# A change to a kernel

A Trainium2 kernel in raw Bass. Each change is traced through the code before it is run; then its result is given, and at the end why.

## The inputs

From the reference program:

~~~python
D_MODEL = 1024
BATCH = 1
SEQ = 512
DEPTH = 2
CHUNK = 64
HEAD_DIM = 64
GROUP_WIDTH = D_MODEL // 4
N_HEADS = GROUP_WIDTH // HEAD_DIM
ROPE_THETA = 10000.0
NEG_INF = -1e30
A_PREV_CHUNKS = 8
REL_CLIP = 128
MLA_NOPE_DIM = HEAD_DIM
MLA_ROPE_DIM = HEAD_DIM // 2
MLA_V_DIM = HEAD_DIM
MLA_Q_RANK = 192
MLA_KV_RANK = 128
Q_BLOCK = 128
SWA_WINDOW = 128
SWA_PREV_CHUNKS = SWA_WINDOW // CHUNK
SWA_KV_HEADS = 2
MEM_LEN = 256
MEM_HEADS = 4
SPLIT_WIDTHS = (
    GROUP_WIDTH, GROUP_WIDTH, GROUP_WIDTH, GROUP_WIDTH,
    MLA_Q_RANK, MLA_KV_RANK, MLA_ROPE_DIM, GROUP_WIDTH,
    GROUP_WIDTH, SWA_KV_HEADS * HEAD_DIM, SWA_KV_HEADS * HEAD_DIM, GROUP_WIDTH,
    GROUP_WIDTH, GROUP_WIDTH,
)
PROJ_WIDTH = sum(SPLIT_WIDTHS)
MIX_WIDTH = D_MODEL
FOURIER_WIDTH = MIX_WIDTH // 2
N_HEADS_2 = (MIX_WIDTH - FOURIER_WIDTH) // HEAD_DIM
N_KV_HEADS = 2
KV_GROUP = N_HEADS_2 // N_KV_HEADS
WINDOW = 128
BLOCK = 128
D_FF = 2816
CONV_WIDTH = 3
EPS = 1e-6
def setup_inputs(seed=0):
    out = dict(first_inputs(seed))
    for name, value in second_inputs(seed + 1).items():
        if name != "x":
            out[name + "_2"] = value
    return out
def setup_inputs(seed=0):
    import zlib
    import numpy as np
    out = dict(_drawn_inputs(seed))
    spreads = {}
    factors = {'rel_bias': 5.623,
     'mla_q_norm': 8.0,
     'w_uq': 2.736,
     'mla_kv_norm': 8.0,
     'swa_sinks': 8.0,
     'norm1_2': 3.302,
     'b_fourier_2': 3.193,
     'q_norm_2': 7.105,
     'k_norm_2': 7.786,
     'sink_2': 8.0,
     'g_fourier_out_2': 6.106,
     'g_attn_out_2': 5.27,
     'norm2_2': 5.481,
     'conv_b_2': 5.363}
    for name, (base, spread) in spreads.items():
        noise = np.random.default_rng([zlib.crc32(name.encode()), seed]).standard_normal(out[name].shape)
        drawn = base * np.exp(spread * noise) if base else spread * noise
        out[name] = __import__('jax').numpy.asarray(drawn.astype(out[name].dtype))
    for name, factor in factors.items():
        out[name] = (out[name] * factor).astype(out[name].dtype)
    return out
~~~

## The kernel

This version passes the check below. Parts that the changes do not touch are left out, as marked.

~~~python
from contextlib import ExitStack
import numpy as np
import concourse.bass as bass
from concourse import mybir
ALU = mybir.AluOpType
ACT = mybir.ActivationFunctionType
AX = mybir.AxisListType
F32 = mybir.dt.float32
F32R = mybir.dt.float32r
I32 = mybir.dt.int32
P = 128
DEPTH = 2
TOK = 512
DM = 1024
KD = DM // P
TT = TOK // P
# ... lines 17 to 25 left out
RING = 4
# ... lines 27 to 43 left out
            c += nf + KD
    return segs
W_IN_TILES = ["ag0", "ag1", "bg0", "bg1", "cg0", "cg1", "mg0", "mg1", "bq0", "bq1", "bkv", "ck",
              "aq0", "aq1", "ak0", "ak1", "av0", "av1", "cq0", "cq1", "mq0", "mq1", "cv"]
def fourier_units(l):
# ... lines 49 to 57 stand in the diff
    def take(*names, banks=range(RING)):
        for name in names:
            b = banks[at[0] % len(banks)]
            plan[name] = (len(plan), b, uses[b])
            uses[b] += 1
            at[0] += 1
# ... lines 64 to 66 left out
    def interleave(items, units):
        n = 0
        for t in range(max(len(items) + 3, len(units))):
            if 2 <= t < len(items) + 2:
                take_on(2 + t % 2, items[t - 2])
            for name in units[t] if t < len(units) else []:
                take_on(n % 2, name)
                n += 1
    for l in range(DEPTH):
        take(("mk", l, 0), ("mk", l, 1), ("mv", l, 0), ("mv", l, 1))
    for l in range(DEPTH):
        take(*[("w", l, t) for t in W_IN_TILES[:22]])
        take(("lat_ms", l), ("w", l, "cv"), ("lat_q", l), ("lat_kv", l))
        take(*[("rot", l, t) for t in ("ck", "cq0", "cq1", "kr")])
        take(*[("tv", l, t) for t in ("av0", "av1", "cv")])
        take(*[("uk", l, h) for h in range(4)], *[("uv", l, t) for t in range(TT)])
        take(*[("uq", l, h) for h in range(4)], *[("rotq", l, h) for h in range(4)])
        take(*[("T", 64 * l + n) for n in range(64)])
        take(*[("wout", l, t) for t in range(KD)])
        take(("mean", l), ("mean_bc", l), ("var", l), ("ln_bc", l))
    for l in range(DEPTH):
        take(("q", l, 0), ("q", l, 1))
        take_on(4, ("ms", 2 * l))
# ... lines 90 to 99 stand in the diff
                take(("gate", l, f))
                if f == 1:
                    take_on(5, ("inv_bc", 2 * l + 1))
                take(("val", l, f))
                if f == 0:
                    take_on(4, ("ms", 2 * l + 1))
            take(*[("down", l, h, t) for t in range(KD)])
    return plan
def vector_columns():
    cols, at = {}, 0
    def add(name, n):
# ... lines 111 to 113 left out
    for name in ("invf64", "invf32", "eps5", "eps6", "eps6x64"):
        add(name, 1)
    for l in range(DEPTH):
        for name, n in (("gq", 2), ("gkv", 1), ("lng", KD), ("lnb", KD), ("sinkc", 4)):
            add((name, l), n)
# ... lines 119 to 129 left out
    for n, it in enumerate(out):
# ... lines 131 to 145 left out
    for n, it in enumerate(out):
        it["n"], it["o"] = 128 + 32 * l + n, 16 + 4 * l + n // 8
    return out
def build(nc, dram, out):
# ... lines 150 to 152 left out
    with ctx:
# ... lines 154 to 177 left out
        rot64 = place("rot64", [P, P], F32)
# ... lines 179 to 182 left out
        cos64 = place("cos64", [P, TOK], F32)
        sin64 = place("sin64", [P, TOK], F32)
# ... lines 185 to 193 left out
        stat = place("stat", [P, 8], F32)
        rtok = place("rtok", [P, 8], F32)
        head_inv = place("head_inv", [P, 5, TT, 2], F32)
# ... lines 197 to 214 left out
        mix_h = place("mix_h", [P, KD, TOK], F32R, union)
        mix_l = place("mix_l", [P, KD, TOK], F32R, union + 16384)
# ... lines 217 to 222 left out
        q2, k2, v2 = place1("q2", [P, 4, TOK]), place1("k2", [P, TOK]), place1("v2", [P, TT, P])
# ... lines 224 to 226 left out
        y_squares = [sq[:, 0, :], sq[:, 1, :], pj_sq[:, 0, :], pj_sq[:, 1, :]]
        ya_squares = [tmp[:, 1, :], tmp[:, 2, :], tmp[:, 3, :], probs[:, 0, :]]
        def head_sq(t):
            return (probs[:, 0, :], probs[:, 1, :], probs[:, 2, :], sq[:, 0, :], sq[:, 1, :])[t]
        def V(name, k=0, n=1, rows=slice(0, P)):
            c0 = vec_cols[name][0] + k
            return vec[rows, c0:c0 + n]
        banks = [ctx.enter_context(nc.psum_tensor(f"ring{i}", [P, 512], F32)) for i in range(RING)]
        s_bank = [ctx.enter_context(nc.psum_tensor(f"scores{i}", [P, 512], F32)) for i in range(2)]
        o_bank = [ctx.enter_context(nc.psum_tensor(f"outs{i}", [P, 512], F32)) for i in range(2)]
        banks += s_bank + o_bank
        sems = {}
        def S(name):
            if name not in sems:
                sems[name] = ctx.enter_context(nc.semaphore(name))
            return sems[name]
# ... lines 243 to 255 left out
        def bank(name):
            return banks[ring[name][1]]
        def wait_full(eng, name, i=None, per=0):
            v = ring[name][0] + 1
            eng.wait_ge(S("ring_full"), v if i is None else i * per + v)
        def freed(name):
            return S(f"ring_freed{ring[name][1]}")
        def wait_taken(eng, name, i=None, per=0):
            v = ring[name][2] + 1
            eng.wait_ge(freed(name), v if i is None else i * per + v)
        ITEMS = [items_block1(l) for l in range(DEPTH)] + [items_block2(l) for l in range(DEPTH)]
        def q_of(it):
            b, t, lo = it["branch"], it["pair"], 64 * it["par"]
# ... lines 269 to 272 left out
        def k_of(it, l):
            b, t, lo, cols = it["branch"], it["pair"], 64 * it["par"], slice(it["k0"] * P, (it["k0"] + it["nb"]) * P)
# ... lines 275 to 313 left out
        def _(pool):
            pool.wait_ge(S("one_row_set"), 1)
            def split(slot, chunk, row, use, width, kind, reuse):
# ... lines 317 to 319 left out
                nc.gpsimd.tensor_tensor(w_hi[:, slot, 0:width], w_stage[:, slot, 0:width], one_row[:, 0:1].to_broadcast([P, width]), ALU.mult).then_inc(S("w_hi_done"), 1)
                pool.wait_ge(S("w_hi_done"), chunk(1))
                nc.gpsimd.tensor_tensor(w_lo[:, slot, 0:width], w_stage[:, slot, 0:width],
                                        w_hi[:, slot, 0:width].bitcast(F32), ALU.subtract).then_inc(S("w_split"), 1)
            stream_loop(pool, split)
        @block.tensor
        def _(pe):
# ... lines 327 to 330 left out
            def mm(o, lhs, rhs, start, stop, last=False):
                ins = nc.tensor.matmul(o, lhs, rhs, start=start, stop=stop, skip_group_check=True)
                if last:
                    ins.then_inc(S("ring_full"), 1)
# ... lines 335 to 342 left out
            def acquire(name, i=None, per=0):
                v = ring[name][2]
                if v > 0:
                    pe.wait_ge(freed(name), v if i is None else i * per + v)
                return bank(name)
# ... lines 348 to 356 left out
            def attention(items, l, between=iter(())):
                N = len(items)
                for t in range(N + 3):
                    if t < N:
# ... lines 361 to 366 left out
                        nc.tensor.matmul(s_bank[n % 2][:, 0:it["nb"] * P], q_of(it), k_of(it, l),
                                         start=True, stop=True, skip_group_check=True).then_inc(S("scores_ready"), 1)
                    if 2 <= t < N + 2:
# ... lines 370 to 372 left out
                        o = acquire(("T", n))
                        for j in range(it["nb"]):
                            ins = nc.tensor.transpose(o[:, j * P:j * P + P], probs[:, n % 3, j * P:j * P + P], ident[:, :])
                        ins.then_inc(S("ring_full"), 1)
                    if t >= 3:
                        it = items[t - 3]
                        n = it["n"]
                        wait_taken(pe, ("T", n))
                        if (t - 3) % 8 == 0 and it["o"] >= 2:
                            pe.wait_ge(S("out_taken"), it["o"] - 1)
                        lo = 64 * it["par"]
                        o = o_bank[it["o"] % 2][lo:lo + 64, it["qt"] * P:it["qt"] * P + P]
                        for j in range(it["nb"]):
                            ins = nc.tensor.matmul(o, v_of(it, l, j), probs_t[:, n % 2, j * P:j * P + P],
                                                   start=(j == 0), stop=(j == it["nb"] - 1), skip_group_check=True)
                        ins.then_inc(S("pv_done"), 1)
                    next(between, None)
                for _ in between:
# ... lines 391 to 397 stand in the diff
                    for name in [("w", l, "mq1"), ("w", l, "mq0"), ("w", l, "ak1"), ("w", l, "ak0"), ("w", l, "aq1"), ("w", l, "aq0"),
                                 ("tv", l, "cv"), ("tv", l, "av0"), ("tv", l, "av1")] + [("uk", l, h) for h in range(4)] + \
                                [("uv", l, t) for t in range(TT)] + [("uq", l, h) for h in range(4)]:
                        wait_taken(pe, name)
            def mean(name, col, tiles, ready, first=True, last=True):
                o = acquire(name) if first else bank(name)
                for k, x in enumerate(tiles):
                    ready(k)
                    rows = x.shape[0]
                    for t in range(TT):
                        ins = nc.tensor.matmul(o[:, col + t:col + t + 1], x[:, t * P:t * P + P], ones[0:rows, 0:1],
                                               start=(first and k == 0 and t == 0), stop=(k == len(tiles) - 1), skip_group_check=True)
                if last:
                    ins.then_inc(S("ring_full"), 1)
            def spread(name, r, col):
                o = acquire(name)
                for t in range(TT):
                    ins = nc.tensor.matmul(o[:, t * P:t * P + P], r[:, col + t:col + t + 1].to_broadcast([P, P]), ident[:, :],
                                           start=True, stop=True, skip_group_check=True)
                ins.then_inc(S("ring_full"), 1)
            def after(name, first):
                return lambda k: pe.wait_ge(S(name), first + k + 1)
            def fourier(l, c0):
                for ch in range(2):
                    c = c0 + 3 + ch
                    begin_chunk(c)
# ... lines 424 to 430 stand in the diff
                               k == 0, k == KD - 1, k == KD - 1)
                        yield
                c = c0 + 5
                begin_chunk(c)
                for t in range(TT):
                    wait_taken(pe, ("u", l, t, 1))
                for f in range(4):
                    for cs in range(2):
                        o = acquire(("A", l, f, cs))
                        for t in range(TT):
# ... lines 441 to 447 stand in the diff
                for cs in range(2):
                    c = c0 + 6 + cs
                    begin_chunk(c)
                    for j in range(4):
                        o = acquire((("Pj", "Qj")[cs], l, j))
                        for f in range(4):
# ... lines 454 to 461 stand in the diff
                begin_chunk(c)
                pe.wait_ge(S("f_split"), 4 * (l + 1))
                for ot in range(4):
                    o = acquire(("y", l, ot))
# ... lines 466 to 468 left out
                    yield
            pe.wait_ge(S("mem_split"), KD)
            pe.wait_ge(S("const_loaded"), 16 * 8)
            for l in range(DEPTH):
                for half in range(2):
                    c = 2 * l + half
                    begin_chunk(c)
                    for t in range(2):
                        o = acquire((("mk", "mv")[half], l, t))
# ... lines 478 to 485 left out
            for l in range(DEPTH):
# ... lines 487 to 513 left out
                for name, src, tile in (("ck", kc[:, :], "ck"), ("cq0", qc[:, 0, :], "cq0"), ("cq1", qc[:, 1, :], "cq1")):
                    wait_taken(pe, ("w", l, tile))
                    o = acquire(("rot", l, name))
                    nc.tensor.matmul(o[:, :], rot64[:, :], src, start=True, stop=True, skip_group_check=True).then_inc(S("ring_full"), 1)
                o = acquire(("rot", l, "kr"))
                nc.tensor.matmul(o[64:96, :], rot32[64:96, :], raw[64:96, 1, :], start=True, stop=True,
                                 skip_group_check=True).then_inc(S("ring_full"), 1)
                for name, src in (("av0", qb[:, 0, :]), ("av1", qb[:, 1, :]), ("cv", qb[:, 2, :])):
# ... lines 522 to 525 left out
                    ins.then_inc(S("ring_full"), 1)
# ... lines 527 to 546 left out
                for h in range(4):
                    wait_taken(pe, ("uq", l, h))
                    o = acquire(("rotq", l, h))
                    nc.tensor.matmul(o[64:96, :], rot32[64:96, :], qb[64:96, h, :], start=True, stop=True,
                                     skip_group_check=True).then_inc(S("ring_full"), 1)
                attention(ITEMS[l], l)
                pe.wait_ge(S("mix_split"), KD * (l + 1))
# ... lines 554 to 565 left out
            for l in range(DEPTH):
                c0 = b2_chunk(l, 0)
                for t in range(4):
# ... lines 569 to 572 left out
                    if t == 1:
                        mean(("ms", 2 * l), 0, [g[:, 0, :]], after("sq_sum", (KD - 1) * (2 * l + 1) - 1))
                    if t == 2:
                        pe.wait_ge(S("norm_inv"), 2 * l + 1)
                        spread(("inv_bc", 2 * l), rtok, 0)
# ... lines 578 to 582 left out
                o = acquire(("tv2", l))
                for j in range(TT):
                    ins = nc.tensor.transpose(o[:, j * P:j * P + P], tmp[:, 3, j * P:j * P + P], ident[:, :])
                ins.then_inc(S("ring_full"), 1)
                o = acquire(("hms", l))
                pe.wait_ge(S("head_sq"), 5 * (l + 1))
                for t in range(5):
                    x = head_sq(t)
                    for j in range(TT):
# ... lines 592 to 601 stand in the diff
                    for h in range(2):
# ... lines 603 to 617 stand in the diff
                    for s in range(2):
                        begin_chunk(i * 2 + (c + s))
                        for t in range(2):
                            name = ("wo", l, 2 * s + t)
                            o = acquire(name, i, 1)
                            for k in range(KD):
                                if s + t == 0:
                                    pe.wait_ge(S("mix_split"), KD * (DEPTH + l) + k + 1)
                                r3(o[:, :], wtile(w_hi, (c + s) % 2, k, t), wtile(w_lo, (c + s) % 2, k, t), mix_h[:, k, :], mix_l[:, k, :],
                                   k == 0, k == KD - 1, k == KD - 1)
                c = c0 + 13
                for h, (f0, nf) in enumerate(HALVES):
                    first = 0
                    if h == 0:
# ... lines 632 to 635 left out
                        mean(("ms", 2 * l + 1), 0, [g[:, 0, :]], after("sq_sum", (KD - 1) * (2 * l + 2) - 1))
# ... lines 637 to 661 left out
        def _(act):
# ... lines 663 to 688 left out
            for l in range(DEPTH):
                for half in range(2):
                    for t in range(2):
                        name = (("mk", "mv")[half], l, t)
                        wait_full(act, name)
                        A((km, vm)[half][:, l, t, :], bank(name)[:, 0:MEM], ACT.Copy).then_inc(freed(name), 1)
            def attention(items, l, after_pair, between=iter(())):
                N = len(items)
                for t in range(N + 6):
                    if t < N:
                        it = items[t]
# ... lines 700 to 704 left out
                        A(probs[:, n % 3, 0:w], s_bank[n % 2][:, 0:w], ACT.Exp, bias=neg_max[:, n % 4:n % 4 + 1],
                          accum_out=row_sum[:, n % 4:n % 4 + 1]).then_inc(S("exp_done"), 1)
                    if 2 <= t < N + 2:
                        it = items[t - 2]
                        n = it["n"]
                        w = it["nb"] * P
                        wait_full(act, ("T", n))
# ... lines 712 to 721 stand in the diff
                act.wait_ge(S("out_taken"), it["o"] + 1)
                A(xh[:, it["tile"], :], g[:, it["tile"], :], ACT.Copy).then_inc(S("mix_hi"), 1)
            for l in range(DEPTH):
                def evac(name, dst, func=ACT.Copy, rows=slice(0, P), cols=slice(0, TOK), **kw):
                    wait_full(act, name)
                    A(dst, bank(name)[rows, cols], func, **kw).then_inc(freed(name), 1)
# ... lines 728 to 731 left out
                for k, (name, rows, sq_rows) in enumerate((("bq0", P, P), ("bq1", 96, 64), ("bkv", P, P))):
                    wait_full(act, w(name))
                    chain.step(A(raw[0:rows, k, :], bank(w(name))[0:rows, :], ACT.Copy))
                    A(tmp[0:sq_rows, k, :], bank(w(name))[0:sq_rows, :], ACT.Square).then_inc(freed(w(name)), 1)
                evac(w("ck"), kc[:, :])
                for t in range(2):
                    evac(w(f"aq{t}"), qa[:, t, :], scale=0.125)
# ... lines 739 to 753 left out
                for t in range(2):
                    name = ("tv", l, f"av{t}")
                    wait_full(act, name)
                    A(va[:, :, t * P:t * P + P], bank(name)[:, :].rearrange("p (j c) -> p j c", j=TT), ACT.Copy).then_inc(freed(name), 1)
                name = ("tv", l, "cv")
                wait_full(act, name)
                A(vc[:, :, :], bank(name)[:, :].rearrange("p (j c) -> p j c", j=TT), ACT.Copy).then_inc(freed(name), 1)
# ... lines 761 to 769 left out
                else:
                    act.wait_ge(S("rope_done"), 11 * DEPTH)
                    load(cos64[:, :], dram["cos_w"], "tables_loaded")
                    load(sin64[:, :], dram["sin_w"], "tables_loaded")
# ... lines 774 to 776 left out
                evac(("var", l), stat[:, 4:8], ACT.Sqrt, cols=slice(0, 4), bias=V("eps5"))
                for k in range(KD):
                    act.wait_ge(S("ln_scaled"), KD * l + k + 1)
                    chain.step(A(xt[:, k, :], xt[:, k, :], ACT.Identity, bias=V(("lnb", l), k)))
                    if l + 1 < DEPTH:
                        A(xh[:, k, :], xt[:, k, :], ACT.Copy).then_inc(S("x_hi"), 1)
                    else:
                        A(xh[:, k, :], xt[:, k, :], ACT.Copy, scale=V(("g1", 0), k)).then_inc(S("x_hi"), 1)
                if l + 1 == DEPTH:
# ... lines 786 to 794 stand in the diff
                    wait_full(act, name)
                    A(head_sq(t), bank(name)[:, :], ACT.Square).then_inc(S("head_sq"), 1)
                name = ("tv2", l)
                wait_full(act, name)
                A(v2[:, :, :], bank(name)[:, :].rearrange("p (j c) -> p j c", j=TT), ACT.Copy).then_inc(freed(name), 1)
                act.wait_ge(S("head_ms"), l + 1)
                chain.step(A(head_inv[:, 0:4, :, :], head_inv[:, 0:4, :, :], ACT.Sqrt, bias=V("eps6x64"), scale=64.0))
                A(head_inv[:, 4, :, :], head_inv[:, 4, :, :], ACT.Sqrt, bias=V("eps6")).then_inc(S("head_std"), 1)
# ... lines 803 to 809 stand in the diff
                            yield
                    for f in range(4):
                        for cs in range(2):
# ... lines 813 to 825 stand in the diff
                        yield
                    yield
                    yield
                    for ot in range(4):
                        name = ("y", l, ot)
                        wait_full(act, name)
                        A(g[:, ot, :], bank(name)[:, :], ACT.Identity, bias=V(("bf", l), ot)).then_inc(freed(name), 1)
                        wait_taken(act, name)
                        A(y_squares[ot], g[:, ot, :], ACT.Square).then_inc(S("y_sq"), 1)
                        yield
                def square_pair(it):
                    k = it["tile"]
# ... lines 838 to 845 stand in the diff
                def prepare_norm(names, gain, gl):
                    for k in range(KD):
                        wait_taken(act, names(k))
                        A(g[:, k, :], xt[:, k, :], ACT.Square).then_inc(S("norm_sq"), 1)
                        A(xh[:, k, :], xt[:, k, :], ACT.Copy, scale=V((gain, gl), k)).then_inc(S("x_hi"), 1)
                prepare_norm(lambda k: ("wo", l, k), "g2", l)
                norm_std(("ms", 2 * l + 1))
                for h, (f0, nf) in enumerate(HALVES):
                    def glu(i, first):
                        for s in range(2):
                            f = FT * l + f0 + first + s
                            for v, kind in enumerate(("gate", "val")):
                                wait_taken(act, (kind, l, f0 + first + s), i, 1)
                                A(g[:, 4 * s + 2 + v, :], g[:, 4 * s + v, :], ACT.Identity, bias=convw[:, l, i * 2 + (f0 + first + s), 4 * v + 3:4 * v + 4],
                                  scale=convw[:, l, i * 2 + (f0 + first + s), 4 * v + 1:4 * v + 2]).then_inc(S("tap_done"), 1)
# ... lines 861 to 878 left out
        def _(dve):
# ... lines 880 to 890 left out
            for k in range(KD):
                dve.wait_ge(S("mem_hi"), k + 1)
                v.tensor_tensor(mem_l[:, k, :], mem_f[:, k, :], mem_h[:, k, :].bitcast(F32), ALU.subtract).then_inc(S("mem_split"), 1)
            dve.wait_ge(S("x_loaded"), 16)
            for k in range(KD):
                dve.wait_ge(S("x_hi"), k + 1)
                v.tensor_tensor(xl[:, k, :], xt[:, k, :], xh[:, k, :].bitcast(F32), ALU.subtract).then_inc(S("x_split"), 1)
# ... lines 898 to 914 left out
            for l in range(DEPTH):
                v.tensor_scalar(nsink[:, 4 * l:4 * l + 4], V(("sinkc", l), 0, 4), -1.0, None, ALU.mult).then_inc(S("nsink_set"), 1)
            dve.wait_ge(S("sines"), 4)
            dve.wait_ge(S("one_row_set"), 1)
            def rope(name, x, rows, cosine, sine, outs, sem):
                wait_full(dve, name)
                t = (probs_t[:, 0, :] if sem == "rope_done" else tmp[:, 2, :])[rows, :]
                v.tensor_tensor(t, bank(name)[rows, :], sine[rows, :], ALU.mult).then_inc(freed(name), 1)
                step(v.tensor_tensor(x, x, cosine[rows, :], ALU.mult))
                wait_taken(dve, name)
                for dst in outs:
                    v.tensor_tensor(dst, x, t, ALU.add).then_inc(S(sem), 1)
            def attention(items, l, after_pair, between=iter(())):
                N = len(items)
                for t in range(N + 6):
                    if t < N:
# ... lines 931 to 934 left out
                        if b == "A":
                            near = min(nb, 2) * P
                            if nb > 2:
                                v.tensor_scalar(sb[:, 0:w - near], sb[:, 0:w - near], bias_r[:, it["h"], 255:256], None, ALU.add).then_inc(S("dve_far"), 1)
# ... lines 939 to 956 left out
                    if 1 <= t <= N:
# ... lines 958 to 960 left out
                        step(v.reciprocal(row_inv[:, n % 4:n % 4 + 1], row_sum[:, n % 4:n % 4 + 1]))
                        v.tensor_scalar(probs[:, n % 3, 0:w], probs[:, n % 3, 0:w], row_inv[:, n % 4:n % 4 + 1], None,
                                        ALU.mult).then_inc(S("probs_ready"), 1)
                    if t >= 4 and (t - 4) % 8 == 7:
                        it = items[t - 4]
                        dve.wait_ge(S("pv_done"), it["n"] + 1)
                        after_pair(it, 0)
                    if t >= 5 and (t - 5) % 8 == 7:
                        after_pair(items[t - 5], 1)
# ... lines 970 to 974 left out
            def gate_pair(it, part):
                tile = it["tile"]
                if part == 0:
                    v.tensor_tensor(g[:, tile, :], o_bank[it["o"] % 2][:, :], g[:, tile, :], ALU.mult).then_inc(S("out_taken"), 1)
# ... lines 979 to 987 stand in the diff
                    dve.wait_ge(S("sq_sum"), (KD - 1) * n + k - 1)
                v.tensor_tensor(g[:, 0, :], g[:, 0, :], g[:, k, :], ALU.add).then_inc(S("sq_sum"), 1)
            x_stage = [1]
            def x_lo(k, gain=None):
                dve.wait_ge(S("x_hi"), KD * x_stage[0] + k + 1)
                if gain is None:
                    ins = v.tensor_tensor(xl[:, k, :], xt[:, k, :], xh[:, k, :].bitcast(F32), ALU.subtract)
                else:
                    ins = v.scalar_tensor_tensor(out=xl[:, k, :], in0=xt[:, k, :], scalar=V(gain, k), in1=xh[:, k, :].bitcast(F32),
                                                 op0=ALU.mult, op1=ALU.subtract)
# ... lines 998 to 1000 left out
            for l in range(DEPTH):
                dve.wait_ge(S("bias_loaded"), 16 * (l + 1))
                for h in range(4):
                    step(v.tensor_tensor(bias_r[:, h, P - 1::-1], bias_r[:, h, P - 1::-1], mask_c[:, P:256], ALU.add))
                wait_taken(dve, ("lat_ms", l))
                v.reciprocal(rtok[:, :], stat[:, :]).then_inc(S("lat_inv"), 1)
                for j, rows, gain, name in ((2, P, V(("gkv", l)), "lat_kv"), (0, P, V(("gq", l)), "lat_q"),
# ... lines 1008 to 1013 left out
                    dve.sem_inc(S("lat_normed"), 1)
                    if j != 0:
                        dve.sem_inc(freed((name, l)), 1)
                for k, (j, rows) in enumerate(((2, P), (0, P), (1, 64))):
                    dve.wait_ge(S("lat_hi"), 3 * l + k + 1)
                    v.tensor_tensor(lat_l[0:rows, j, :], raw[0:rows, j, :], lat_h[0:rows, j, :].bitcast(F32), ALU.subtract).then_inc(S("lat_split"), 1)
                full = slice(0, P)
# ... lines 1021 to 1031 left out
                def centred_pair(k):
                    dve.wait_ge(S("centred_sq"), KD * l + k + 1)
                    v.tensor_tensor(g[:, k - 1, :], g[:, k - 1, :], g[:, k, :], ALU.add).then_inc(S("centred_sum"), 1)
                for k in range(KD):
                    wait_full(dve, ("wout", l, k))
                    v.scalar_tensor_tensor(out=xt[:, k, :], in0=xt[:, k, :], scalar=ALPHA, in1=bank(("wout", l, k))[:, :], op0=ALU.mult,
                                           op1=ALU.add).then_inc(freed(("wout", l, k)), 1)
                    if k >= 1:
# ... lines 1040 to 1043 left out
                        v.tensor_tensor(g[:, 0, :], xt[:, 0, :] if k == 1 else g[:, 0, :], xt[:, k, :], ALU.add).then_inc(S("res_sum"), 1)
                wait_full(dve, ("mean", l))
                step(v.tensor_copy(stat[:, 0:4], bank(("mean", l))[:, 0:4]))
                dve.sem_inc(freed(("mean", l)), 1)
                dve.sem_inc(S("mean_in"), 1)
                wait_full(dve, ("mean_bc", l))
                for k in range(KD):
                    wait_taken(dve, ("wout", l, k))
                    v.tensor_tensor(xt[:, k, :], xt[:, k, :], bank(("mean_bc", l))[:, :], ALU.subtract).then_inc(S("centred"), 1)
# ... lines 1053 to 1056 left out
                dve.sem_inc(freed(("mean_bc", l)), 1)
                wait_taken(dve, ("var", l))
                v.reciprocal(rtok[:, 0:4], stat[:, 4:8]).then_inc(S("ln_inv"), 1)
                wait_full(dve, ("ln_bc", l))
                for k in range(KD):
                    v.scalar_tensor_tensor(out=xt[:, k, :], in0=xt[:, k, :], scalar=V(("lng", l), k), in1=bank(("ln_bc", l))[:, :],
                                           op0=ALU.mult, op1=ALU.mult).then_inc(S("ln_scaled"), 1)
# ... lines 1064 to 1066 left out
                dve.sem_inc(freed(("ln_bc", l)), 1)
# ... lines 1068 to 1072 left out
            for l in range(DEPTH):
                def norm_inv(n):
                    wait_taken(dve, ("ms", n))
                    v.reciprocal(rtok[:, 0:4], stat[:, 0:4]).then_inc(S("norm_inv"), 1)
                    name = ("inv_bc", n)
# ... lines 1078 to 1097 stand in the diff
                    name = ("q", l, t) if t < 4 else ("k", l)
                    dve.wait_ge(S("head_sq"), 5 * l + t + 1)
                    v.scalar_tensor_tensor(out=q2[:, t, :] if t < 4 else k2[:, :], in0=bank(name)[:, :], scalar=V(("qn" if t < 4 else "kn", l)),
                                           in1=tmp[:, 0, :], op0=ALU.mult, op1=ALU.mult).then_inc(freed(name), 1)
                name = ("v", l)
                wait_full(dve, name)
                v.tensor_tensor(tmp[:, 3, :], bank(name)[:, :], tmp[:, 0, :], ALU.mult).then_inc(freed(name), 1)
                name = ("hms", l)
                wait_full(dve, name)
                step(v.tensor_tensor(rtok[:, 4:8], rtok[:, 0:4], rtok[:, 0:4], ALU.mult))
                inv2 = rtok[:, 4:8].unsqueeze(1).unsqueeze(3).to_broadcast([P, 5, TT, 2])
                v.tensor_tensor(head_inv[:, :, :, :], bank(name)[:, 0:40].rearrange("p (t j h) -> p t j h", t=5, j=TT), inv2,
# ... lines 1110 to 1131 stand in the diff
                            v.scalar_tensor_tensor(out=u_l[:, t, cols], in0=bank(name)[:, 0:256], scalar=rtok[:, t:t + 1],
                                                   in1=u_h[:, t, cols].bitcast(F32), op0=ALU.mult, op1=ALU.subtract).then_inc(freed(name), 1)
                            yield
                    for f in range(4):
                        for cs in range(2):
                            name = ("A", l, f, cs)
# ... lines 1138 to 1146 stand in the diff
                        wait_full(dve, name)
                        ft = sq[:, j % 2, :]
                        step(v.tensor_tensor(ft[:, 0:257], pj[:, j, 0:257], bank(name)[:, 0:257], ALU.subtract))
                        v.tensor_tensor(ft[:, 257:512], pj[:, j, 255:0:-1], bank(name)[:, 255:0:-1], ALU.add).then_inc(freed(name), 1)
                        wait_taken(dve, name)
                        dve.sem_inc(S("f_ready"), 1)
                        dve.wait_ge(S("f_hi"), 4 * l + j + 1)
# ... lines 1154 to 1168 stand in the diff
                    add_residual(("wo", l, k), k)
                    if k >= 2:
                        square_sum(2 * l + 1, k - 1)
                    if k >= 1:
# ... lines 1173 to 1176 left out
                for h, (f0, nf) in enumerate(HALVES):
                    def glu(i, first):
                        for s in range(2):
                            f = FT * l + f0 + first + s
                            for kind, c in (("gate", 0), ("val", 1)):
                                name = (kind, l, f0 + first + s)
                                wait_full(dve, name, i, 4)
                                v.tensor_tensor(g[:, 4 * s + c, :], bank(name)[:, :], tmp[:, 0, :], ALU.mult).then_inc(freed(name), 1)
                            for kind, c, sem in (("gate", 0, "gate_conv"), ("val", 1, "val_conv")):
# ... lines 1186 to 1189 left out
                                v.scalar_tensor_tensor(out=cc[:, 0:TOK - 1], in0=hh[:, 1:TOK], scalar=convw[:, l, i * 2 + (f0 + first + s), 4 * c + 2:4 * c + 3],
                                                       in1=cc[:, 0:TOK - 1], op0=ALU.mult, op1=ALU.add).then_inc(S(sem), 1)
                            dve.wait_ge(S("val_conv"), i * 2 + (f + 1))
                            dve.wait_ge(S("silu_done"), i * 2 + (f + 1))
                            v.tensor_tensor(g[:, 4 * s, :], g[:, 4 * s + 2, :], g[:, 4 * s + 3, :], ALU.mult).then_inc(S("prod_done"), 1)
                            dve.wait_ge(S("act_hi"), i * 2 + (f + 1))
                            v.tensor_tensor(act_l[:, i * 2 + (first + s), :], g[:, 4 * s, :], act_h[:, i * 2 + (first + s), :].bitcast(F32),
                                            ALU.subtract).then_inc(S("act_split"), 1)
# ... lines 1198 to 1220 left out
def head_cols(heads, first=0):
# ... lines 1222 to 1234 left out
        for name, first in (("aq", 0), ("ak", 256), ("av", 512), ("ag", 768), ("bg", 1376), ("mq", 2400), ("mg", 2656)):
            for t in range(2):
                cols[f"{name}{t}"] = w[:, first + t * P:first + t * P + P]
        for name, first in (("cq", 1632), ("cg", 2144)):
# ... lines 1239 to 1325 left out
        put(("gf", l), by_tile(x["g_fourier_out_2"][l]))
        put(("ga", l), by_tile(x["g_attn_out_2"][l][head_cols(w_order)]))
# ... lines 1328 to 1343 left out
~~~

## The check

Each version is built for the chip and then run in the instruction-level simulator with its race detector on. The run must end, and the outputs must be finite and agree with the reference within bounds. A version can fail by a data race, a semaphore race, a deadlock, NaN or inf, wrong values, a read of memory that it has not written, or a refusal by the build. The simulator fills memory that was never written with NaN and refuses most reads of bytes that still belong to an earlier tile.

## Change 1, to the kernel above

~~~diff
--- before.py
+++ after.py
@@ -49,9 +49,9 @@
     units = []
     for c in range(2):
         for t in range(TT):
-            units += [[], [("u", l, t, c)]]
-    units += [[("A", l, f, c) for c in range(2)] for f in range(4)]
-    units += [[("Pj", l, j), ("Pj", l, j + 1)] for j in (0, 2)] + [[("Qj", l, j)] for j in range(4)]
+            units += [[], [("u", l, t, c)]] if c == 0 else [[("u", l, t, c)]]
+    units += [[("A", l, f, c)] for f in range(4) for c in range(2)]
+    units += [[("Pj", l, j)] for j in range(4)] + [[("Qj", l, j)] for j in range(4)]
     return units + [[], []] + [[("y", l, o)] for o in range(4)]
 def ring_plan():
     plan, uses, at = {}, [0] * 8, [0]
@@ -90,10 +90,9 @@
         take(("q", l, 2))
         take_on(5, ("inv_bc", 2 * l))
         take(("q", l, 3), ("k", l), ("v", l))
-        take(("tv2", l), ("hms", l), *[("rq", l, t) for t in range(4)], ("k_bc", l), ("rq", l, 4))
+        take(("tv2", l), ("hms", l), *[("rq", l, t) for t in range(5)], ("k_bc", l))
         interleave([("T", 128 + 32 * l + n) for n in range(32)], fourier_units(l))
-        take(("yf_ms", l), ("yf_bc", l))
-        take(("ya_ms", l), ("ya_bc", l))
+        take(("mix_ms", l), ("yf_bc", l), ("ya_bc", l))
         take(*[("wo", l, t) for t in range(KD)])
         for h, (f0, nf) in enumerate(HALVES):
             for f in range(f0, f0 + nf):
@@ -391,7 +390,7 @@
                     pass
             def operands_ready(it, l):
                 if it["branch"] == "W":
-                    pe.wait_ge(S("rope2_done"), 5 * l + 5)
+                    wait_taken(pe, ("k_bc", l))
                     wait_taken(pe, ("tv2", l))
                 else:
                     pe.wait_ge(S("rope_done"), 11 * l + 11)
@@ -424,7 +423,7 @@
                     for t in range(TT):
                         o = acquire(("u", l, t, ch))
                         for k in range(KD):
-                            if k == KD // 2:
+                            if ch == 0 and k == KD // 2:
                                 yield
                             r3(o[:, 0:256], xh[:, k, t * P:t * P + P], xl[:, k, t * P:t * P + P],
                                w_hi[:, c % 2, k * 256:k * 256 + 256], w_lo[:, c % 2, k * 256:k * 256 + 256],
@@ -441,7 +440,7 @@
                             w = slice(t * 2 * SEQF + cs * SEQF, t * 2 * SEQF + cs * SEQF + SEQF)
                             r3(o[:, 0:SEQF], u_h[:, t, f * P:f * P + P], u_l[:, t, f * P:f * P + P], w_hi[:, c % 2, w], w_lo[:, c % 2, w],
                                t == 0, t == TT - 1, t == TT - 1)
-                    yield
+                        yield
                 for f in (2, 3):
                     for cs in range(2):
                         wait_taken(pe, ("A", l, f, cs))
@@ -454,8 +453,7 @@
                             w = slice(f * TOK + j * P, f * TOK + j * P + P)
                             r3(o[:, 0:SEQF], w_hi[:, c % 2, w], w_lo[:, c % 2, w], a_h[:, f, cs * SEQF:cs * SEQF + SEQF],
                                a_l[:, f, cs * SEQF:cs * SEQF + SEQF], f == 0, f == 3, f == 3)
-                        if cs == 1 or j % 2 == 1:
-                            yield
+                        yield
                 yield
                 yield
                 c = c0 + 8
@@ -592,10 +590,10 @@
                         ins = nc.tensor.matmul(o[:, 8 * t + 2 * j:8 * t + 2 * j + 2], x[:, j * P:j * P + P], head_ones[:, 0:P:HD],
                                                start=(t == 0 and j == 0), stop=True, skip_group_check=True)
                 ins.then_inc(S("ring_full"), 1)
-                for t in range(4):
-                    wait_taken(pe, ("q", l, t))
+                for t in range(5):
+                    wait_taken(pe, ("q", l, t) if t < 4 else ("k", l))
                     o = acquire(("rq", l, t))
-                    nc.tensor.matmul(o[:, :], rot64[:, :], q2[:, t, :], start=True, stop=True, skip_group_check=True).then_inc(S("ring_full"), 1)
+                    nc.tensor.matmul(o[:, :], rot64[:, :], q2[:, t, :] if t < 4 else k2[:, :], start=True, stop=True, skip_group_check=True).then_inc(S("ring_full"), 1)
                 pe.wait_ge(S("head_inv"), l + 1)
                 o = acquire(("k_bc", l))
                 for j in range(TT):
@@ -603,15 +601,11 @@
                         ins = nc.tensor.matmul(o[h * HD:h * HD + HD, j * P:j * P + P], head_inv[:, 4, j, h:h + 1].to_broadcast([P, HD]),
                                                ident[:, :], start=True, stop=True, skip_group_check=True)
                 ins.then_inc(S("ring_full"), 1)
-                wait_taken(pe, ("k_bc", l))
-                o = acquire(("rq", l, 4))
-                nc.tensor.matmul(o[:, :], rot64[:, :], k2[:, :], start=True, stop=True, skip_group_check=True).then_inc(S("ring_full"), 1)
                 attention(ITEMS[DEPTH + l], l, fourier(l, c0))
-                mean(("yf_ms", l), 0, y_squares[0:3:2], after("y_sum", 2 * l))
-                pe.wait_ge(S("yf_inv"), l + 1)
-                spread(("yf_bc", l), rtok, 4)
-                mean(("ya_ms", l), 0, ya_squares[0:3:2], after("ya_sum", 2 * l))
-                pe.wait_ge(S("ya_inv"), l + 1)
+                mean(("mix_ms", l), 0, y_squares[0:1], after("y_sum", 3 * l + 2), last=False)
+                mean(("mix_ms", l), 4, ya_squares[0:1], after("ya_sum", 3 * l + 2), first=False)
+                pe.wait_ge(S("mix_inv"), l + 1)
+                spread(("yf_bc", l), rtok, 0)
                 spread(("ya_bc", l), rtok, 4)
                 c = c0 + 9
                 with pe.Fori(0, 2) as i:
@@ -712,10 +706,10 @@
                         if t >= 4:
                             act.wait_ge(S("pv_done"), n - 1)
                         A(probs_t[:, n % 2, 0:w], bank(("T", n))[:, 0:w], ACT.Copy).then_inc(freed(("T", n)), 1)
+                    if t >= 5 and (t - 5) % 8 == 7:
+                        after_pair(items[t - 5])
                     if t >= 1:
                         next(between, None)
-                    if t >= 5 and (t - 5) % 8 == 7:
-                        after_pair(items[t - 5])
                 for _ in between:
                     pass
             def split_pair(it):
@@ -786,9 +780,9 @@
                     for k in range(KD):
                         A(g[:, k, :], xt[:, k, :], ACT.Square).then_inc(S("norm_sq"), 1)
             for l in range(DEPTH):
-                def norm_std(name):
+                def norm_std(name, n=4, scale=1.0):
                     wait_full(act, name)
-                    A(stat[:, 0:4], bank(name)[:, 0:4], ACT.Sqrt, bias=V("eps6"), scale=2.0 if name[0] in ("yf_ms", "ya_ms") else 1.0).then_inc(freed(name), 1)
+                    A(stat[:, 0:n], bank(name)[:, 0:n], ACT.Sqrt, bias=V("eps6"), scale=scale).then_inc(freed(name), 1)
                 norm_std(("ms", 2 * l))
                 for t in range(5):
                     name = ("q", l, t) if t < 4 else ("k", l)
@@ -803,7 +797,8 @@
                 def fourier():
                     for ch in range(2):
                         for t in range(TT):
-                            yield
+                            if ch == 0:
+                                yield
                             name = ("u", l, t, ch)
                             wait_full(act, name)
                             A(u_h[:, t, ch * 256:ch * 256 + 256], bank(name)[:, 0:256], ACT.Copy, scale=rtok[:, t:t + 1]).then_inc(S("u_hi"), 1)
@@ -813,13 +808,12 @@
                             name = ("A", l, f, cs)
                             wait_full(act, name)
                             A(a_h[:, f, cs * SEQF:cs * SEQF + SEQF], bank(name)[:, 0:SEQF], ACT.Copy).then_inc(S("a_hi"), 1)
-                        yield
+                            yield
                     for j in range(4):
                         name = ("Pj", l, j)
                         wait_full(act, name)
                         A(pj[:, j, :], bank(name)[:, 0:SEQF], ACT.Copy).then_inc(freed(name), 1)
-                        if j % 2 == 1:
-                            yield
+                        yield
                     for j in range(4):
                         act.wait_ge(S("f_ready"), 4 * l + j + 1)
                         A(f_h[:, j, :], sq[:, j % 2, :], ACT.Copy).then_inc(S("f_hi"), 1)
@@ -838,8 +832,7 @@
                     act.wait_ge(S("out_taken"), it["o"] + 1)
                     A(ya_squares[k], g[:, 4 + k, :], ACT.Square).then_inc(S("ya_sq"), 1)
                 attention(ITEMS[DEPTH + l], l, square_pair, fourier())
-                norm_std(("yf_ms", l))
-                norm_std(("ya_ms", l))
+                norm_std(("mix_ms", l), 8, 2.0)
                 for k in range(KD):
                     act.wait_ge(S("mix_normed"), KD * l + k + 1)
                     A(mix_h[:, k, :], g[:, k, :], ACT.Copy).then_inc(S("mix_hi"), 1)
@@ -979,9 +972,6 @@
                 else:
                     dve.wait_ge(S("mix_hi"), it["o"] + 1)
                     v.tensor_tensor(xl[:, tile, :], g[:, tile, :], xh[:, tile, :].bitcast(F32), ALU.subtract).then_inc(S("mix_split"), 1)
-            def take_pair(it, part):
-                if part == 0:
-                    v.tensor_copy(g[:, 4 + it["tile"], :], o_bank[it["o"] % 2][:, :]).then_inc(S("out_taken"), 1)
             def square_sum(n, k):
                 dve.wait_ge(S("norm_sq"), KD * n + k + 1)
                 if k >= 2:
@@ -1078,20 +1068,19 @@
                     wait_full(dve, name)
                     v.tensor_copy(tmp[:, 0, :], bank(name)[:, :]).then_inc(freed(name), 1)
                     wait_taken(dve, name)
-                def square_pairs(name, squares):
-                    for k in (0, 2):
-                        dve.wait_ge(S(f"{name}_sq"), 4 * l + k + 2)
-                        v.tensor_tensor(squares[k], squares[k], squares[k + 1], ALU.add).then_inc(S(f"{name}_sum"), 1)
-                def branch_norm(name, gain, first):
-                    wait_taken(dve, (f"{name}_ms", l))
-                    v.reciprocal(rtok[:, 4:8], stat[:, 0:4]).then_inc(S(f"{name}_inv"), 1)
-                    bc = (f"{name}_bc", l)
+                def sum_squares(name, squares, k):
+                    dve.wait_ge(S(f"{name}_sq"), 4 * l + k + 1)
+                    if k >= 2:
+                        dve.wait_ge(S(f"{name}_sum"), 3 * l + k - 1)
+                    v.tensor_tensor(squares[0], squares[0], squares[k], ALU.add).then_inc(S(f"{name}_sum"), 1)
+                def branch_norm(k):
+                    bc = ("yf_bc" if k < 4 else "ya_bc", l)
                     wait_full(dve, bc)
-                    for k in range(4):
-                        v.scalar_tensor_tensor(out=g[:, first + k, :], in0=g[:, first + k, :], scalar=V(gain, k), in1=bank(bc)[:, :],
-                                               op0=ALU.mult, op1=ALU.mult).then_inc(S("mix_normed"), 1)
-                    dve.wait_ge(S("mix_normed"), KD * l + first + 4)
-                    dve.sem_inc(freed(bc), 1)
+                    v.scalar_tensor_tensor(out=g[:, k, :], in0=g[:, k, :], scalar=V(("gf" if k < 4 else "ga", l), k % 4), in1=bank(bc)[:, :],
+                                           op0=ALU.mult, op1=ALU.mult).then_inc(S("mix_normed"), 1)
+                def mix_lo(k):
+                    dve.wait_ge(S("mix_hi"), KD * (DEPTH + l) + k + 1)
+                    v.tensor_tensor(mix_l[:, k, :], g[:, k, :], mix_h[:, k, :].bitcast(F32), ALU.subtract).then_inc(S("mix_split"), 1)
                 norm_inv(2 * l)
                 dve.wait_ge(S("tables_loaded"), 32)
                 for t in range(5):
@@ -1110,22 +1099,24 @@
                                 ALU.mult).then_inc(freed(name), 1)
                 wait_taken(dve, name)
                 dve.sem_inc(S("head_ms"), 1)
-                dve.wait_ge(S("head_std"), l + 1)
-                v.reciprocal(head_inv[:, :, :, :], head_inv[:, :, :, :]).then_inc(S("head_inv"), 1)
-                for t in range(4):
-                    wait_taken(dve, ("q", l, t))
-                    rope(("rq", l, t), q2[:, t, :], full, cos64, sin64, [q2[:, t, :]], "rope2_done")
-                    dve.wait_ge(S("rope2_done"), 5 * l + t + 1)
+                for t in range(5):
+                    x = q2[:, t, :] if t < 4 else k2[:, :]
+                    wait_taken(dve, ("q", l, t) if t < 4 else ("k", l))
+                    if t >= 1:
+                        dve.wait_ge(S("rope2_done"), 5 * l + t)
+                    rope(("rq", l, t), x, full, cos64, sin64, [x], "rope2_done")
+                    if t == 2:
+                        dve.wait_ge(S("head_std"), l + 1)
+                        v.reciprocal(head_inv[:, :, :, :], head_inv[:, :, :, :]).then_inc(S("head_inv"), 1)
+                dve.wait_ge(S("rope2_done"), 5 * l + 5)
                 name = ("k_bc", l)
-                wait_taken(dve, ("k", l))
                 wait_full(dve, name)
                 v.tensor_tensor(k2[:, :], k2[:, :], bank(name)[:, :], ALU.mult).then_inc(freed(name), 1)
-                wait_taken(dve, name)
-                rope(("rq", l, 4), k2[:, :], full, cos64, sin64, [k2[:, :]], "rope2_done")
                 def fourier():
                     for ch in range(2):
                         for t in range(TT):
-                            yield
+                            if ch == 0:
+                                yield
                             name = ("u", l, t, ch)
                             cols = slice(ch * 256, ch * 256 + 256)
                             dve.wait_ge(S("u_hi"), 8 * l + 4 * ch + t + 1)
@@ -1138,9 +1129,9 @@
                             cols = slice(cs * SEQF, cs * SEQF + SEQF)
                             dve.wait_ge(S("a_hi"), 8 * l + 2 * f + cs + 1)
                             v.tensor_tensor(a_l[:, f, cols], bank(name)[:, 0:SEQF], a_h[:, f, cols].bitcast(F32), ALU.subtract).then_inc(freed(name), 1)
+                            yield
+                    for j in range(4):
                         yield
-                    yield
-                    yield
                     for j in range(4):
                         name = ("Qj", l, j)
                         wait_taken(dve, ("Pj", l, j))
@@ -1154,15 +1145,28 @@
                         v.tensor_tensor(f_l[:, j, :], ft, f_h[:, j, :].bitcast(F32), ALU.subtract).then_inc(S("f_split"), 1)
                         dve.wait_ge(S("f_split"), 4 * l + j + 1)
                         yield
+                def take_pair(it, part):
+                    k = it["tile"]
+                    if part == 0:
+                        v.tensor_copy(g[:, 4 + k, :], o_bank[it["o"] % 2][:, :]).then_inc(S("out_taken"), 1)
+                    elif k >= 1:
+                        if k == 3:
+                            for j in range(1, 4):
+                                sum_squares("y", y_squares, j)
+                        sum_squares("ya", ya_squares, k)
                 attention(ITEMS[DEPTH + l], l, take_pair, fourier())
-                square_pairs("y", y_squares)
-                branch_norm("yf", ("gf", l), 0)
-                square_pairs("ya", ya_squares)
-                branch_norm("ya", ("ga", l), 4)
+                wait_taken(dve, ("mix_ms", l))
+                v.reciprocal(rtok[:, :], stat[:, :]).then_inc(S("mix_inv"), 1)
                 for k in range(KD):
-                    dve.wait_ge(S("mix_hi"), KD * (DEPTH + l) + k + 1)
-                    v.tensor_tensor(mix_l[:, k, :], g[:, k, :], mix_h[:, k, :].bitcast(F32), ALU.subtract).then_inc(S("mix_split"), 1)
-                def add_residual(name, k, lo=None):
+                    branch_norm(k)
+                    if k >= 2:
+                        mix_lo(k - 2)
+                dve.wait_ge(S("mix_normed"), KD * (l + 1))
+                dve.sem_inc(freed(("yf_bc", l)), 1)
+                dve.sem_inc(freed(("ya_bc", l)), 1)
+                mix_lo(KD - 2)
+                mix_lo(KD - 1)
+                def add_residual(name, k):
                     wait_full(dve, name)
                     v.tensor_tensor(xt[:, k, :], xt[:, k, :], bank(name)[:, :], ALU.add).then_inc(freed(name), 1)
                 for k in range(KD):
~~~

### Trace

Step 1. The diff, hunk by hunk.
- `fourier_units`: ch 1 `u` units, `A` and `Pj` go one per unit.
- `ring_plan`: `rq` 4 moves before `k_bc`; four `yf/ya` takes become `mix_ms, yf_bc, ya_bc`.
- PE: `operands_ready` waits for `k_bc` taken; the yields in `fourier` move; five `rq` come before `k_bc`; two `mean` calls share `mix_ms`, then `mix_inv` and two spreads.
- ACT: `after_pair` goes before `next(between)`; `norm_std` gets n and scale; yields move.
- DVE: `sum_squares`, `branch_norm(k)` and `mix_lo`; the rope loop covers five tiles with the `head_inv` reciprocal after t=2, and k2 is scaled last; `take_pair` does the sums; `rtok[:, :]` is written from `stat[:, :]`.

Step 2. Does the plan's order equal PE's `ring_full` order? Units: 8 + 4 + 8 + 4 + 4 + 2 + 4 = 34, inside `max(35, 34)`. PE for ch 0 yields at k==4 and after each t, so u(0,0) fills in segment 1, u(1,0) in 3 and u(3,0) in 7, as `[[], [u]]` says. ch 1 fills in 8..11, A in 12..19, Pj in 20..23, Qj in 24..27, two are blank, y is 30..33. At each t PE issues the transpose before `next(between)`, and `interleave` takes T before the units. The orders agree. After attention comes mix_ms, yf_bc, ya_bc, then wo, as planned.

Step 3. Do ACT and DVE keep the same segments? ACT: ch 0 has a yield before and after, so u fills segments 1,3,5,7; ch 1 8..11; A 12..19; Pj 20..23; f 24..27; blank 28,29; y 30..33. DVE: the same for u and A, four blanks for Pj, Q in 24..27. ACT runs segment s at t=s+1. DVE's `next` is among lines left out; the old layout already made PE at segment 16 wait for DVE's segment 15, the same distance as now (12 on 11, 20 on 19), so no new gap is introduced.

Step 4. Can the sums inside attention deadlock? DVE part 1 at t=8k+12 waits `ya_sq >= 4l+k+1`. ACT squares pair k at t=8k+12 after `out_taken`, which DVE part 0 gave at t=8k+11. For k=2, t=28: DVE stands on `ya_sq` before its Q segment, and ACT's segment 27 wants `f_ready` from DVE. With the old ACT order this would cycle. The new order runs `after_pair` first, so ACT squares, DVE proceeds, and `f_ready` follows. For k=1, t=20: ACT needs T(18), which PE issues before its segment-20 wait on A(3,1). No cycle there. For k=3, t=36: y_sq 4 comes from ACT at t=34, and PE's y at 30..33 needs `f_split`, DVE segment 27. This is reachable too.

Step 5. Counts of the sums. ya: k=1 waits `ya_sq` 4l+2, no sum wait; k=2 waits `ya_sum` 3l+1; k=3 waits 3l+2; three increments. y: j=1..3, likewise. PE's `after("y_sum", 3 * l + 2)` with k=0 waits 3l+3: exact. This assumes pairs arrive in tile order 0..3; the deciding lines 131 to 145 are left out.

Step 6. Are the square buffers free? sq0 and sq1 held `ft`; ACT writes y squares only after y is full, and PE's y waited `f_split` 4(l+1), after the last reads of `ft` and `pj`. tmp 2 and 3 were last used by rope2 and tv2, and both are behind `operands_ready`. probs 0 is written for k=3 after `out_taken` of the last pair, which followed `pv_done` of every item. The in-place sums read squares whose semaphore DVE has waited on. That access holds.

Step 7. `mix_ms` in one PSUM bank. The first call starts at k=0,t=0 with start=True, clearing the written bits of the bank; columns 1..3 overwrite. The second has first=False, so start is False; columns 4..7 find bits clear and overwrite. The Trainium skill (PSUM) describes exactly this idiom, with `first_mm` only on the first matmul and disjoint columns. Only the second call has last=True, so `ring_full` rises once; matmuls complete in program order, so the y columns are also complete then.

Step 8. The norm. ACT writes stat 0:8 with scale 2.0; the passing code used 2.0 for both halves. DVE waits `mix_ms` taken, writes rtok 0:8, and raises `mix_inv`; PE spreads columns 0 and 4 after l+1. Earlier readers of rtok 0:4 on ACT and PE were the `u_h` scales (DVE waited `u_hi`) and the inv_bc spread (waited full). Later `norm_inv` follows both `wait_full` of the broadcasts.

Step 9. `branch_norm` and `mix_lo`. k=0,1 normalise; k=2 normalises, then mix_lo(0) waits `mix_hi` KD*(DEPTH+l)+1, which ACT gives after `mix_normed` KD*l+1. After k=7, mix_lo(5); then the wait for `mix_normed` KD*(l+1), both banks freed once, then mix_lo 6 and 7. The count of `mix_split` stays 8, in k order. The wo group takes four ring banks per trip, so `acquire(name, i, 1)` still advances by one per trip despite the shifted phase. `mix_h` is written only after `mix_ms` was read, which follows all of PE's attention and y work.

Step 10. rq and k_bc. Going from q0 as slot 0: q 0..3, k 0, v 1, tv2 2, hms 3, rq0..3 at 0..3, rq4 0, k_bc 1. rq2 needs tv2 freed by ACT, rq3 needs hms freed by DVE before its ropes; rq4 needs rq0; k_bc needs rq1 and `head_inv`. DVE raises `head_inv` after rope 2, behind `head_std`, which needs only `head_ms`, already given. Nothing circles.

Step 11. Is the rope safe? PE's rq4 waits k taken, so k2 is written. `wait_full` puts PE's read of x before `x*cosine`. tmp 2 is reused only after `rope2_done` 5l+t. The last multiply waits 5l+5, so k2 is complete. PE's scores wait k_bc taken, which implies all five ropes and, through k_bc's matmuls, `head_inv`; the removed `rope2_done` wait is covered. The values hold because the scale is one per token and head, and the rotation mixes only inside a head.

Step 12. Weighing. No fault appears in the printed lines. The riskiest new access is the sum inside attention, with the f handshake at t=28; ACT's `after_pair(items[t - 5])` ahead of `next(between, None)` closes it. The remaining doubt is the unseen tile order and DVE's lag. The forecast is a pass.

Verdict before the run: it passes the check (chance of passing: 85 in 100).

### Result

The version passed the check.

## Why change 1 passed

A near version deadlocked:

~~~text
DeadlockException: Deadlock detected!
simulate(): machine quiescent with 8 timeline(s) still parked — deadlock:
  Core 0: DVE waits for ACT, ACT waits for DVE.
  The program has branches, so an instruction said to be still to come may never run.
  Core 0: DVE is stuck at I-11482 (EventSemaphore, just before kernel.py:1075): ya_sq (Sem160) is 2 and must be >= 3. ACT I-8554 (Activation, kernel.py:833) would add 1, but comes 1 instruction after I-8552, where ACT is stuck; 5 more instructions would add to it.
[cut]
~~~

From that version to this one:

~~~diff
--- before.py
+++ after.py
@@ -707,8 +707,8 @@
                             act.wait_ge(S("pv_done"), n - 1)
                         A(probs_t[:, n % 2, 0:w], bank(("T", n))[:, 0:w], ACT.Copy).then_inc(freed(("T", n)), 1)
+                    if t >= 5 and (t - 5) % 8 == 7:
+                        after_pair(items[t - 5])
                     if t >= 1:
                         next(between, None)
-                    if t >= 5 and (t - 5) % 8 == 7:
-                        after_pair(items[t - 5])
                 for _ in between:
                     pass
~~~

The riskiest point is the third pair (k = 2) at t = 28. DVE's `take_pair` part 1 calls `sum_squares("ya", ya_squares, k)`, which waits for `ya_sq` 4l + 3. ACT's generator reaches its fourth f step in the same trip (24 to 27 run at t = 25 to 28) and waits `act.wait_ge(S("f_ready"), 4 * l + j + 1)`, an increment that DVE's Q segment gives.

ACT runs its instructions in program order, so the square must be issued before that wait. `after_pair(items[t - 5])` ahead of `next(between, None)` does this: the square needs only `out_taken`, which DVE gave at t = 27. DVE then passes and produces `f_ready`.

The near version differs only in that order. Its message has DVE stuck with `ya_sq` 2 where 3 is needed (l = 0, k = 2), and the Activation that would add 1 still behind ACT's stuck I-8552. ACT's own wait is cut from the message; `f_ready` is the likely one.

The rule comes from the code and the message: two in-order streams must not each place the other's awaited increment behind its own wait.

On a chip. No chip run of this version is shown, and a pass in the simulator leaves that open.

The trace in hindsight. The forecast was right. Step 4 decided it: it named k = 2, t = 28, `ya_sq` against `f_ready`, and said "With the old ACT order this would cycle", which the near run shows, with `f_ready` likely. Step 3 and Step 4 rested on the left-out place of DVE's `next`, and Step 5 on the left-out tile order. The near run's wait for 3 fits the third pair having tile 2. The pass settles those doubts for the simulator, as it does the shared `mix_ms` bank of Step 7 and the k2 scaling after the rope in Step 11.

To carry over. When work that waits on another engine is moved inside an interleaved loop, list each engine's waits and increments in program order for the trips where the two handshakes meet, and check that the two engines do not each issue the other's awaited increment behind their own wait.
